# A change to a kernel

A Trainium2 kernel in raw Bass. Each change is traced through the code before it is run; then its result is given, and at the end why.

## The inputs

From the reference program:

~~~python
D_MODEL = 1024
BATCH = 1
SEQ = 256
DEPTH = 2
CHUNK = 64
N_MIXERS = 2
HEAD_SIZE = 64
N_HEADS = D_MODEL // HEAD_SIZE
D_FF = 4 * D_MODEL
CONV_WIDTH = 3
D_DECAY_LORA = 64
D_AAA_LORA = 64
D_MV_LORA = 32
D_GATE_LORA = 160
N_CONV_LAYERS = (DEPTH + 1) // 2
N_RWKV_LAYERS = DEPTH // 2
N_VRES = max(N_RWKV_LAYERS - 1, 0)
N_MOD = 6
NORM_EPS = 1e-6
GN_EPS = 64e-5
Q_BLOCK = 128
HEAD_DIM = 64
A_HEADS = D_MODEL // HEAD_DIM
A_KV_HEADS = 4
IDX_HEADS = 8
IDX_DIM = 64
TOPK_MAX = 256
B_HEADS = D_MODEL // HEAD_DIM
D_FF_2 = 4 * D_MODEL
ROPE_THETA = 10000.0
EPS = 1e-6
N_A = DEPTH // 2
N_B = DEPTH - N_A
A_Q = A_HEADS * HEAD_DIM
A_KV = A_KV_HEADS * HEAD_DIM
A_QI = IDX_HEADS * IDX_DIM
A_IN = A_Q + 2 * A_KV + A_QI + IDX_DIM + IDX_HEADS
A_SPLITS = [A_Q, A_Q + A_KV, A_Q + 2 * A_KV, A_Q + 2 * A_KV + A_QI, A_Q + 2 * A_KV + A_QI + IDX_DIM]
B_QK = B_HEADS * HEAD_DIM
B_KV_IN = 2 * B_QK + B_HEADS
_drawn_inputs = setup_inputs
def setup_inputs(seed=0):
    out = dict(first_inputs(seed))
    for name, value in second_inputs(seed + 1).items():
        if name != "x":
            out[name + "_2"] = value
    return out
def setup_inputs(seed=0):
    import zlib
    import numpy as np
    out = dict(_drawn_inputs(seed))
    spreads = {}
    factors = {'rw_w1': 6.603,
     'rw_w2': 5.769,
     'rw_a0': 2.797,
     'rw_a1': 3.127,
     'rw_a2': 2.884,
     'rw_ln_w': 2.964,
     'rw_ln_b': 4.306,
     'g_kv_2': 29.45,
     'g_attn_b_2': 28.976,
     'g_mlp_2': 4.816,
     'g_final_2': 30.468}
    for name, (base, spread) in spreads.items():
        noise = np.random.default_rng([zlib.crc32(name.encode()), seed]).standard_normal(out[name].shape)
        drawn = base * np.exp(spread * noise) if base else spread * noise
        out[name] = __import__('jax').numpy.asarray(drawn.astype(out[name].dtype))
    for name, factor in factors.items():
        out[name] = (out[name] * factor).astype(out[name].dtype)
    return out
~~~

## The kernel

This version passes the check below. Parts that the changes do not touch are left out, as marked.

~~~python
from contextlib import ExitStack
import concourse.bass as bass
import numpy as np
from concourse import mybir
ALU = mybir.AluOpType
ACT = mybir.ActivationFunctionType
F32 = mybir.dt.float32
F32R = mybir.dt.float32r
AX_X = mybir.AxisListType.X
P = 128
SEQ = 256
D = 1024
KT = D // P
QT = SEQ // P
FF = 4 * D
GROUPS = FF // D
# ... lines 17 to 21 left out
UC = 256
UPD = D // UC
# ... lines 24 to 26 left out
RD, RA, RG = 64, 64, 160
# ... lines 28 to 32 left out
VEC_ADA_B, VEC_NORM_G, VEC_CONV_W, VEC_MU = 0, 96, 128, 152
VEC_W0, VEC_A0, VEC_KK, VEC_KA, VEC_RK, VEC_LNW, VEC_LNB = 200, 208, 216, 224, 232, 240, 248
VEC_C, VEC_FINAL, VEC_GA, VEC_GKV, VEC_GB, VEC_GMLP, VEC_GFIN = 256, 264, 272, 280, 288, 296, 312
N_VEC = 320
# ... lines 37 to 41 left out
CONST_COLS, CONST_AT = {}, [0]
# ... lines 43 to 82 left out
def build(nc, A, out):
    with ExitStack() as ctx:
        sems = {}
        def sem(name):
            if name not in sems:
                sems[name] = ctx.enter_context(nc.semaphore(name))
            return sems[name]
# ... lines 90 to 95 left out
        def at(name, shape, off, dt=F32):
            return nc.alloc_sbuf_tensor_at(name, shape, dt, offset=off)
        def new(name, shape, dt=F32):
            return at(name, shape, here(4 * int(np.prod(shape[1:]))), dt)
        FM = [P, KT, SEQ]
        FMB = 4 * KT * SEQ
        NSTAGE = 4
# ... lines 103 to 106 left out
        act_off = [here(FMB) for _ in range(4)]
        h_hi, h_lo, z_hi, z_lo = (at(n, FM, o, F32R) for n, o in zip(("h_hi", "h_lo", "z_hi", "z_lo"), act_off))
        tmp_off = top[0]
        tmp = new("tmp", FM)
        sq = new("sq", FM)
        r_off = [here(FMB) for _ in range(6)]
        scr_off = here(26 * 1024)
        part_cols = [CONST_AT[i + 1] - CONST_AT[i] for i in range(3)]
        const_off = [here(4 * part_cols[0])]
        const_off += [here(4 * max(part_cols[1:]))] * 2
        const = [at(f"const{i}", [P, n], o) for i, (n, o) in enumerate(zip(part_cols, const_off))]
        vecT = new("vecT", [P, N_VEC])
        mods = [new(f"mod{i}", [P, 48]) for i in range(2)]
# ... lines 120 to 125 stand in the diff
            return const[i][:, lo - CONST_AT[i]:hi - CONST_AT[i]]
        ident, mean_w, ones_w, head_ones, head_mean, rot_w = (c_(n) for n in ("ident", "mean", "ones", "head_ones", "head_mean", "rot"))
        level_t = c_("level_t").rearrange("p (j q) -> p j q", j=6)
        admit, causal = c_("admit"), c_("causal")
        PACK = P + SEQ
        KEYS = (P, SEQ)
# ... lines 132 to 141 stand in the diff
        PADT = SEQ + 2
        u_pad = at("u_pad", [P, KT, PADT], scr_off)
# ... lines 144 to 146 left out
        RW = [at(f"rw{i}", FM, r_off[i]) for i in range(6)]
# ... lines 148 to 154 left out
        lora_in_w, lora_in_a, lora_in_g = rw_c, rw_a, rw_v
# ... lines 156 to 210 left out
        acc = [ctx.enter_context(nc.psum_tensor(f"acc{i}", [P, 2, SEQ], F32)) for i in range(4)]
        un = [ctx.enter_context(nc.psum_tensor(f"un{i}", [P, 2, SEQ], F32)) for i in range(2)]
        stat_ps = ctx.enter_context(nc.psum_tensor("stat_ps", [P, 2, SEQ], F32))
        misc = ctx.enter_context(nc.psum_tensor("misc", [P, 2, SEQ], F32))
# ... lines 215 to 230 left out
        def cols(w, c0, n=UC, r0=0):
            return [(0, n, w[r0:r0 + D, c0:c0 + n].rearrange("(t p) n -> p t n", p=P))]
# ... lines 233 to 249 left out
        U_CONV_IN = add_dense(A["conv_w_in"][0], 3 * D)
        U_CONV_OUT = add_dense(A["conv_w_out"][0], D)
        U_MLP = [add_mlp(A["mlp_w1"][0], A["mlp_w2"][0])]
# ... lines 253 to 277 left out
        NU = len(units)
# ... lines 279 to 294 left out
        N_CONV, N_MLP0, N_RW, N_MLP1, N_FIN1, N_A, N_MLP2, N_B, N_MLP3, N_OUT = range(10)
        N_MLP = [N_MLP0, N_MLP1, N_MLP2, N_MLP3]
        H_BASE = {N_CONV: 0, N_MLP0: 8, N_MLP1: 16, N_A: 24, N_MLP2: 32, N_B: 40, "B_q": 48, N_MLP3: 56}
        H_ODD_ON_POOL = [H_BASE[n] for n in (N_A, N_MLP2, N_B, N_MLP3)]
        ROPE_USE = (0, 1, 2, 3, 5, 6, 7, 8)
        ROPE_KI, ROPE_QI, ROPE_K, ROPE_Q, N_ROPE = 0, 1, 3, 4, 8
        const_in, const_b_in, x_loaded, vec_loaded, lora_loaded, bf_loaded = (sem(n) for n in ("const_in", "const_b_in", "x_loaded", "vec_loaded", "lora_loaded", "bf_loaded"))
        landed = [sem(f"unit_landed{i}") for i in range(NSTAGE)]
        hi_made, lo_made, unit_done, un_free = (sem(n) for n in ("hi_made", "lo_made", "unit_done", "un_free"))
# ... lines 304 to 319 stand in the diff
            wkv_prepare += [("t1", j, 0), ("t1", j, 1), ("dx", j, 0), ("dx", j, 1)]
        WKV_CHAIN_AFTER = (0, 1, 2, 4, 6, 8, 10, 12, 14, 16, 18, 20)
        wkv_chain = [(step, c, c // 2) for c in range(CHUNKS) for step in ("rhs", "u", "sy")]
        WKV_STEPS = []
        for n, step in enumerate(wkv_prepare):
# ... lines 325 to 332 left out
        def wkv_steps(p):
            for step, j, h in WKV_STEPS:
                chain_step = step in ("rhs", "u", "sy")
# ... lines 336 to 358 stand in the diff
                    sp.dma_start(lora1[:, :, RD:RD + RA], A["rw_a1"][0].rearrange("(t p) n -> p t n", p=P)).then_inc(lora_loaded, 16)
                    sp.dma_start(lora1[:, :, RD + RA:], A["rw_g1"][0].rearrange("(t p) n -> p t n", p=P)).then_inc(lora_loaded, 16)
                    sp.dma_start(lora_w2[0:RD, :], A["rw_w2"][0]).then_inc(lora_loaded, 16)
                    sp.dma_start(lora_w2[RD:RD + RA, :], A["rw_a2"][0]).then_inc(lora_loaded, 16)
                    sp.dma_start(lora_g2a[:, :], A["rw_g2"][0, 0:P, :]).then_inc(lora_loaded, 16)
                    sp.dma_start(lora_g2b[:, :], A["rw_g2"][0, P:RG, :]).then_inc(lora_loaded, 16)
                if u == U_MLP[1] + UPD:
                    sp.wait_ge(sem("x_ready"), 8 * N_MLP1 + 8)
                    sp.dma_start(const[2][:], A["const_table"][:, CONST_AT[2]:]).then_inc(const_b_in, 16)
# ... lines 368 to 379 stand in the diff
            sp.dma_start(out_v, out_tok[:]).then_inc(sem("stored"), 16)
            sp.wait_ge(sem("stored"), 16)
        tp_done, x_ready = sem("tp_done"), sem("x_ready")
        sq_ready, stat_done, log_done, ms_ready, root_ready = (sem(n) for n in ("sq_ready", "stat_done", "log_done", "ms_ready", "root_ready"))
# ... lines 384 to 400 left out
        f_abs, f_exp, f_one, f_log, f_ready, f_bcast, cumk_ready, cumq_ready = (
# ... lines 402 to 411 stand in the diff
            chain = sem("pool_chain")
            count = [0]
            def link(ins):
# ... lines 415 to 454 stand in the diff
            for m in (b_bd, k_bd, v_bd, ar[0], ar[1]):
                ins = G.memset(m[:], 0.0)
# ... lines 457 to 474 left out
            def build_ar(p):
# ... lines 476 to 485 left out
                G.tensor_tensor(m[:, :, P:P + CHUNK], in_chunks(rw_r, p, 0, P), wc, ALU.mult).then_inc(sem("built"), 1)
            def gate_products(p):
                spread = lambda vec: vecT[:, vec + p:vec + p + 1].to_broadcast([P, SEQ])
                link(G.tensor_tensor(rw_c[:, p, :], rw_r[:, p, :], rw_k[:, p, :], ALU.mult))
                G.tensor_tensor(rw_c[:, p, :], rw_c[:, p, :], spread(VEC_RK), ALU.mult).then_inc(rk_ready, 1)
                if p == 0:
                    pool.wait_ge(lora2_out, 20)
# ... lines 493 to 498 stand in the diff
                        pool.wait_ge(sem("inv_ready"), 12 * p + 2)
                    else:
                        pool.wait_ge(sem("t1_done"), 10 * p + 2 * (j - 2))
                    G.tensor_tensor(n_m[(j - 1) % 2][:], n_t[:], level_t[:, j, :].unsqueeze(1).to_broadcast([P, CHUNKS, P]), ALU.mult)\
# ... lines 503 to 509 left out
            for step, j in GROUP_POOL:
                if step == "weigh":
                    pool.wait_ge(yc_ready, j + 1)
                    t = slice(*GN_GROUPS[j])
                    G.tensor_tensor(rw_k[:, t, :], y_wkv[:, t, :], rw_k[:, t, :], ALU.mult).then_inc(weighed, 1)
                elif step == "gate":
                    pool.wait_ge(bonus_shifted, j + 1)
                    t = slice(2 * j, 2 * j + 2)
                    G.tensor_tensor(rw_v[:, t, :], rw_v[:, t, :], g_wkv[:, t, :], ALU.mult).then_inc(bonus_gated, 1)
                else:
# ... lines 520 to 522 left out
                    G.tensor_tensor(rw_k[:, t, :], rw_k[:, t, :], rw_v[:, t, :], ALU.add).then_inc(group_done, 1)
            def odd_lows(n):
                for k in range(1, KT, 2):
                    pool.wait_ge(h_hi_made, H_BASE[n] + k + 1)
                    G.tensor_tensor(h_lo[:, k, :], tmp[:, k, :], h_hi[:, k, :].bitcast(F32), ALU.subtract).then_inc(h_odd_made, 1)
# ... lines 528 to 551 left out
        def _(act):
            A_ = nc.scalar.activation
            def split_half(u, s):
# ... lines 555 to 562 left out
                A_(w_hi[u % 2][:, half, 0:n], stage[u % NSTAGE][:, half, 0:n], ACT.Copy).then_inc(hi_made, 1)
            def split(u):
                split_half(u, 0)
                split_half(u, 1)
            chain = sem("act_chain")
            count = [0]
            def link(ins):
                count[0] += 1
                ins.then_inc(chain, 1)
                act.wait_ge(chain, count[0])
# ... lines 573 to 592 left out
            def norm_root(n):
                act.wait_ge(stat_done, n + 1)
                A_(rstd[:, 1, :], stat_ps[:, 0, :], ACT.Ln, bias=eps_norm).then_inc(log_done, 1)
                act.wait_ge(log_done, n + 1)
                A_(rstd[:, 2, :], rstd[:, 1, :], ACT.Exp, scale=-0.5).then_inc(root_ready, 1)
            def norm_split(base, hi, shift):
                for t in range(KT):
                    act.wait_ge(normed, base + t + 1)
                    if shift is None:
                        A_(hi[:, t, :], tmp[:, t, :], ACT.Copy).then_inc(h_hi_made, 1)
                    else:
                        A_(hi[:, t, :], tmp[:, t, :], ACT.Identity, bias=shift[:, t:t + 1]).then_inc(h_hi_made, 1)
            def z_split(zc, j):
                act.wait_ge(zf_ready, zf_count(zc))
                A_(z_hi[:, 2 * j:2 * j + 2, :], zf[zc % 2][:], ACT.Copy).then_inc(z_hi_made, 1)
            def evac(u, v, dst, scale=1.0):
                act.wait_ge(unit_done, u + 1)
                A_(dst, un[v % 2][:], ACT.Copy, scale=scale).then_inc(un_free, 1)
            def mlp(m, n_next):
                u, v, zc = U_MLP[m], V_MLP[m], Z_MLP[m]
                for g in range(GROUPS):
                    for j in range(UPD):
# ... lines 615 to 617 left out
                        if j < UPD - 1:
                            split(uu + 2)
                            z_split(zc + UPD * g + j, j)
                        else:
# ... lines 622 to 639 stand in the diff
                    evac(U_CONV_IN + j, V_CONV + j, dst)
# ... lines 641 to 647 stand in the diff
            def mix_split(m):
                act.wait_ge(mix_ready, m + 1)
                A_(mix_dst[m // KT][:, m % KT, :], mixf[:, m % 4, :], ACT.Copy).then_inc(mix_hi, 1)
            for t in range(KT + 2):
                if t < KT:
                    act.wait_ge(hs_normed, t + 1)
                    A_(tmp[:, t, :], tmp[:, t, :], ACT.Identity, bias=mods[1][:, t:t + 1]).then_inc(hs_shifted, 1)
# ... lines 655 to 658 left out
            def wkv_build(p):
# ... lines 660 to 669 left out
                A_(v_bd[HD:P, :, CHUNK:P], v[HD:P], ACT.Copy).then_inc(v_built, 1)
            def lora1_outs(n):
# ... lines 672 to 674 left out
                if n == 0:
                    A_(lora_h[0:RD, 0, :], acc[0][0:RD, 0, :], ACT.Tanh).then_inc(lora1_out, 1)
                elif n == 1:
                    A_(lora_h[RD:RD + RA, 1, :], acc[1][RD:RD + RA, 0, :], ACT.Copy).then_inc(lora1_out, 1)
                else:
                    A_(lora_h[:, 2, :], acc[2][:, 0, :], ACT.Sigmoid).then_inc(lora1_out, 1)
                    A_(lora_h[0:RG - P, 3, :], acc[3][0:RG - P, 0, :], ACT.Sigmoid).then_inc(lora1_out, 1)
            def lora2_outs(which):
                dst, vec = ((rw_a, VEC_A0), (rw_c, VEC_W0))[which]
                for t in range(KT):
                    if t % 2 == 0:
                        act.wait_ge(lora2_done, 4 * which + t // 2 + 1)
                    A_(dst[:, t, :], acc[t // 2][:, t % 2, :], ACT.Sigmoid, bias=vecT[:, vec + t:vec + t + 1]).then_inc(lora2_out, 1)
            for j in range(12):
                dst = (rw_k, rw_r, rw_v)[j // 4]
# ... lines 690 to 863 left out
        def _(dve):
# ... lines 865 to 867 left out
            def link(ins):
                count[0] += 1
                ins.then_inc(chain, 1)
                dve.wait_ge(chain, count[0])
# ... lines 872 to 879 left out
            def split(u):
                split_half(u, 0)
                split_half(u, 1)
# ... lines 883 to 893 left out
            def norm_split(base, g, shift, hi, lo):
                for t in range(KT + 2):
                    if t < KT:
                        if base == H_BASE["B_q"] and t % 2:
                            dve.wait_ge(h_odd_made, KT // 2 * H_ODD_ON_POOL.index(H_BASE[N_B]) + t // 2 + 1)
                        norm_mul(tmp, t, g).then_inc(normed, 1)
                    if t >= 2 and base in H_ODD_ON_POOL:
                        if t % 2 == 0:
                            k = t - 2
                            dve.wait_ge(h_hi_made, base + k + 1)
                            V.tensor_tensor(lo[:, k, :], tmp[:, k, :], hi[:, k, :].bitcast(F32), ALU.subtract).then_inc(h_lo_made, 2)
                    elif t >= 2:
                        k = t - 2
                        dve.wait_ge(h_hi_made, base + k + 1)
                        if shift is None:
                            ins = V.tensor_tensor(lo[:, k, :], tmp[:, k, :], hi[:, k, :].bitcast(F32), ALU.subtract)
                        else:
                            ins = V.scalar_tensor_tensor(out=lo[:, k, :], in0=tmp[:, k, :], scalar=shift[:, k:k + 1],
                                                         in1=hi[:, k, :].bitcast(F32), op0=ALU.add, op1=ALU.subtract)
                        ins.then_inc(h_lo_made, 1)
# ... lines 914 to 933 left out
            def mlp(m, gate):
                u, v, zc = U_MLP[m], V_MLP[m], Z_MLP[m]
                for g in range(GROUPS):
                    for j in range(UPD):
                        uu = u + 2 * UPD * g + j
                        k = zc + UPD * g + j
                        dve.wait_ge(relu_ready, 4 * GROUPS * m + UPD * g + j + 1)
# ... lines 941 to 944 left out
                        if j < UPD - 1:
                            split(uu + 2)
                            z_split(k, j)
                        else:
# ... lines 949 to 961 stand in the diff
            V.tensor_copy(vecT[:], flat(un[0])[:, 0:N_VEC]).then_inc(un_free, 1)
# ... lines 963 to 965 left out
            dve.wait_ge(silu_e, 1)
# ... lines 967 to 1014 stand in the diff
                if j < 8:
                    split(U_CONV_IN + j + 2)
                else:
                    k = j - 8
                    t0 = 2 * k
                    dve.wait_ge(unit_done, U_CONV_IN + j + 1)
# ... lines 1021 to 1030 left out
                                                         op0=ALU.mult, op1=ALU.add)
                        link(ins)
# ... lines 1033 to 1050 stand in the diff
                c = VEC_MU + 8 * which + t
                return V.scalar_tensor_tensor(out=dst, in0=sq[:, t, :], scalar=vecT[:, c:c + 1], in1=tmp[:, t, :], op0=ALU.mult, op1=ALU.add)
            mix_dst = ((h_hi, h_lo), (z_hi, z_lo), (h_hi, h_lo))
# ... lines 1054 to 1058 left out
            def mix_low(m):
                hi, lo = mix_dst[m // KT]
                if m == KT:
# ... lines 1062 to 1068 stand in the diff
                if 1 <= t <= KT:
                    k = t - 1
# ... lines 1071 to 1075 left out
            def mixes(m0, m1):
                for m in range(m0, m1 + 2):
                    if m < m1:
# ... lines 1079 to 1085 stand in the diff
                if j == 4:
                    dve.wait_ge(unit_done, U_RWK + 4)
                    mixes(2 * KT, 3 * KT)
                split(U_RWK + j + 2)
# ... lines 1090 to 1096 left out
                if j == 6:
                    for k in range(4):
                        dve.wait_ge(ss_done, k + 1)
                        V.tensor_scalar(tmp[:, 2 * k:2 * k + 2, :], acc[k][:], 1e-24, None, ALU.max).then_inc(ss_ready, 1)
# ... lines 1101 to 1105 left out
                if j == 8:
                    link(V.scalar_tensor_tensor(out=tmp[:], in0=tmp[:], scalar=-3.0, in1=sq[:], op0=ALU.add, op1=ALU.mult))
# ... lines 1108 to 1113 stand in the diff
                    for t in range(KT):
                        ins = V.tensor_scalar(tmp[:, t, :], rw_a[:, t, :], -1.0, vecT[:, VEC_KA + t:VEC_KA + t + 1], ALU.add, ALU.mult)
# ... lines 1116 to 1138 left out
            for slot in range(PAIRS + 1):
                for n, (step, p, j, h) in enumerate(wkv_steps(slot)):
                    half, half2 = slice(2 * h, 2 * h + 2), slice(2 * P * h, 2 * P * (h + 1))
                    xt = inv_t[p % 2]
                    if step == "gram":
# ... lines 1144 to 1146 left out
                        V.tensor_tensor(n_t[:, half, :], raw_n, bc4(c_("before"), 2), ALU.mult)
                        V.tensor_tensor(n_m[0][:, half, :], raw_n, bc4(level_t[:, 1, :], 2), ALU.mult)
                        link(V.tensor_tensor(lrb_t[p % 2][:, half, :], acc[h][:, :, P:P + CHUNK], bc4(c_("upto"), 2), ALU.mult))
                        V.tensor_tensor(xt[:, half, :], xt[:, half, :], bc4(ident, 2), ALU.add).then_inc(inv_ready, 1)
                    elif step == "tok":
                        raw_k = acc[2 + h]
                        V.tensor_tensor(lak_t[p % 2][:, half, :], raw_k[:, :, 0:P], bc4(c_("before"), 2), ALU.mult)
# ... lines 1154 to 1161 left out
                    elif step == "sy":
                        c = j
                        last = w_end[:, p, c:c + 1]
                        if c < CHUNKS - 1:
# ... lines 1166 to 1170 left out
                            if c == 0:
                                V.tensor_scalar(state[0][:], stat_ps[:, 0, 0:P], last, None, ALU.mult).then_inc(state_ready, 1)
# ... lines 1173 to 1241 left out
            def scores(qt):
                dst = score[:, QUERY[qt]]
# ... lines 1244 to 1318 left out
            for t in range(KT):
                norm_mul(tmp, t, vecT[:, VEC_GFIN:VEC_GFIN + KT]).then_inc(normed, 1)
# ... lines 1321 to 1325 left out
        def _(pe):
            MM = nc.tensor.matmul
# ... lines 1328 to 1351 left out
            def sum_squares(n, t):
                pe.wait_ge(sq_ready, 8 * n + t + 1)
# ... lines 1354 to 1359 stand in the diff
            def norm_stats(n):
                for t in range(KT):
                    sum_squares(n, t)
            def keep_warm(v, n):
                free_bank(v)
                for _ in range(n):
                    MM(flat(un[v % 2]), ident, const[0][:, 0:2 * SEQ], start=True, stop=True)
# ... lines 1367 to 1372 stand in the diff
                sum_squares(n, KT - 2)
                sum_squares(n, KT - 1)
            def h_ready(base):
                def ready(kt):
                    if kt % 2 and base in H_ODD_ON_POOL:
                        pe.wait_ge(h_odd_made, KT // 2 * H_ODD_ON_POOL.index(base) + kt // 2 + 1)
                    else:
                        pe.wait_ge(h_lo_made, base + kt + 1)
# ... lines 1381 to 1401 stand in the diff
                ins = nc.tensor.transpose(flat0[:, P * i:P * i + n], vec_in[0:n, i, :], ident[0:n, 0:n])
            ins.then_inc(tp_done, 1)
            pe.wait_ge(x_loaded, 16)
            for j in range(4):
# ... lines 1406 to 1409 left out
                for m in range(2):
# ... lines 1411 to 1446 stand in the diff
                pe.wait_ge(lora_mixed, n + 1)
                c0 = (0, RD, RD + RA)[n]
                outs = ((acc[0][0:RD, 0, :], c0, RD),), ((acc[1][RD:RD + RA, 0, :], c0, RA),), ((acc[2][:, 0, :], c0, P), (acc[3][0:RG - P, 0, :], c0 + P, RG - P))
                for out_, c, m in outs[n]:
                    for t in range(KT):
                        ins = MM(out_, lora1[:, t, c:c + m], (lora_in_w, lora_in_a, lora_in_g)[n][:, t, :], start=(t == 0), stop=(t == KT - 1))
# ... lines 1453 to 1466 left out
            for j in range(12):
                free_bank(V_RKV + j)
                unit(U_RWK + j, un[(V_RKV + j) % 2], ((h_hi, h_lo), (z_hi, z_lo), (h_hi, h_lo))[j // 4],
# ... lines 1470 to 1472 left out
                if 7 <= j <= 8:
# ... lines 1474 to 1479 stand in the diff
                            ins = MM(acc[k][:, m, :], head_ones, tmp[:, 2 * k + m, :], start=True, stop=True)
# ... lines 1481 to 1591 left out
            def attention(kind, k_of, v_of):
                b = HEADS * kind
                for i in range(-3, HEADS + 1):
# ... lines 1595 to 1604 left out
                    if 0 <= i < HEADS:
# ... lines 1606 to 1609 left out
                        dst = flat((stat_ps, misc)[i % 2])
# ... lines 1611 to 1732 left out
~~~

## The check

Each version is built for the chip and then run in the instruction-level simulator with its race detector on. The run must end, and the outputs must be finite and agree with the reference within bounds. A version can fail by a data race, a semaphore race, a deadlock, NaN or inf, wrong values, a read of memory that it has not written, or a refusal by the build. The simulator fills memory that was never written with NaN and refuses most reads of bytes that still belong to an earlier tile.

## Change 1, to the kernel above

~~~diff
--- before.py
+++ after.py
@@ -120,6 +120,7 @@
         gain = new("gain", [P, 4, KT])
         small = new("small", [P, 64])
         rstd = new("rstd", [P, 3, SEQ])
+        c_rep = new("c_rep", [P, KT, 32])
         def c_(name):
             lo, hi = CONST_COLS[name]
             i = max(i for i in range(3) if CONST_AT[i] <= lo)
@@ -132,10 +133,9 @@
         QUERY = (slice(0, P), slice(P, PACK))
         x_in = at("x_in", [P, QT, D], scr_off)
         vec_in = at("vec_in", [P, 3, P], scr_off + 8192)
-        ada_acc = at("ada_acc", [P, 6 * D], r_off[0])
-        ada_first = [at(f"ada_first{i}", [P, KT, UC], o) for i, o in enumerate(act_off + [tmp_off] + r_off[3:6])]
-        ada_dve = ada_first[6]
-        ada_pool = [ada_first[5], ada_first[7]]
+        ada_off = act_off + [tmp_off] + r_off[0:5]
+        ada_buf = [at(f"ada_buf{i}", [P, 2, D], o) for i, o in enumerate(ada_off)]
+        ada_row = [at(f"ada_row{i}", [P, 2 * P], r_off[5] + 1024 * i) for i in range(2)]
         c_silu = small[:, 0:8]
         eps_norm, eps_group = small[:, 32:33], small[:, 33:34]
         b_gate = at("b_gate", FM, scr_off + 16 * 1024)
@@ -304,16 +304,32 @@
         VEC_DMAS = 2
         def freed(v):
             return v + 1 if v < V_X else v - 3
-        N_ADA = 6 * D // UC
+        ADA_SETS = 12
+        ADA_PIECES = 4
+        N_ADA = ADA_SETS * ADA_PIECES
         ADA_FIRST = 8
-        ADA_PE = (2, 7)
-        ADA_ORDER = (2, 0, 1, 3, 4, 7, 5, 6)
-        ADA_DVE = (1, 3, 5) + tuple(range(9, 20, 2)) + tuple(range(N_ADA + 2, 2 * N_ADA, 3))
-        ADA_POOL = tuple(a for a in range(2 * N_ADA) if a not in ADA_DVE + ADA_PE)
-        def ada_cols(a):
-            return cols(A["ada_w"][a // N_ADA], a % N_ADA * UC)[0][2]
-        def ada_count(units_of, a_end):
-            return sum(a < a_end for a in units_of)
+        ADA_ONCE, ADA_RING = 5, 5
+        def ada_slot(k):
+            return k if k < ADA_ONCE else ADA_ONCE + (k - ADA_ONCE) % ADA_RING
+        def ada_landing(k):
+            return (k - ADA_FIRST) // ADA_RING + 1
+        def ada_src(k):
+            s, q = k // ADA_PIECES, k % ADA_PIECES
+            w = A["ada_w"][s // 6]
+            return w[2 * P * q:2 * P * (q + 1), D * (s % 6):D * (s % 6 + 1)].rearrange("(t p) n -> p t n", p=P)
+        def ada_after(slot):
+            return ADA_FIRST + slot if ADA_FIRST + slot < N_ADA else None
+        def ada_set_copied_at(slot):
+            return slot // 4 + 2 if slot % 4 == 3 and slot // 4 + 2 < ADA_SETS else None
+        def ada_set_turned_at(slot):
+            return ada_set_copied_at(slot - 1) if slot else None
+        def ada_set_added_at(slot):
+            return ada_set_copied_at(slot - 2) if slot > 1 else None
+        S_CONV, S_OUT, S_MLP = 0, 12, 16
+        def ada_sums(s):
+            return acc[0] if s == 1 else misc
+        def ada_turns(s):
+            return acc[1] if s == 1 else stat_ps
         WKV_LEVELS = range(1, 6)
         wkv_prepare = [("gram", 0, 0), ("gram", 0, 1), ("tok", 0, 0), ("tok", 0, 1), ("x1", 0, 0), ("x1", 0, 1)]
         for j in WKV_LEVELS:
@@ -336,23 +352,28 @@
                 if 0 <= p - chain_step < PAIRS:
                     yield step, p - chain_step, j, h
         block = ctx.enter_context(nc.Block())
+        ada_first_landed = [sem(f"ada_first_landed{i}") for i in range(ADA_FIRST)]
+        ada_landed = [sem(f"ada_landed{i}") for i in range(ADA_RING)]
+        ada_used, ada_copied, ada_turned, ada_added = (sem(n) for n in ("ada_used", "ada_copied", "ada_turned", "ada_added"))
+        const_mid_in = sem("const_mid_in")
         @block.sync
         def _(sp):
             sp.dma_start(vec_in[:, 0:2, :], A["vec_table"][0:2 * P].rearrange("(t r) q -> r t q", r=P)).then_inc(vec_loaded, 16)
             sp.dma_start(vec_in[0:N_VEC - 2 * P, 2, :], A["vec_table"][2 * P:]).then_inc(vec_loaded, 16)
-            for i in range(2):
-                sp.dma_start(const[i][:], A["const_table"][:, CONST_AT[i]:CONST_AT[i + 1]]).then_inc(const_in, 16)
+            sp.dma_start(const[0][:], A["const_table"][:, CONST_AT[0]:CONST_AT[1]]).then_inc(const_in, 16)
             sp.dma_start(x_in[:], A["x"][0].rearrange("(a p) d -> p a d", p=P)).then_inc(x_loaded, 16)
-            for a in range(ADA_FIRST):
-                sp.dma_start(ada_first[a][:], ada_cols(a)).then_inc(sem(f"ada_first_landed{a}"), 16)
-            ada_at = [U_CONV_IN + NSTAGE] + [U_CONV_IN + 2 * k + 8 for k in range(5)] + [U_MLP[0] + 1] +\
-                [U_MLP[0] + 8 * g + d + 7 for g in range(GROUPS) for d in (UPD, UPD + 2)][:-1]
             def load_unit(u):
                 if u >= NSTAGE:
                     sp.wait_ge(lo_made, 2 * (u - NSTAGE + 1))
                 for lo, hi, src in units[u]:
                     sp.dma_start(stage[u % NSTAGE][:, :, lo:hi], src).then_inc(landed[u % NSTAGE], 32 // len(units[u]))
-            for u in range(NU):
+            for k in range(ADA_FIRST):
+                if k == ADA_FIRST - 1:
+                    load_unit(0)
+                sp.dma_start(ada_buf[ada_slot(k)][:], ada_src(k)).then_inc(ada_first_landed[k], 16)
+            for u in range(1, NU):
+                if u == U_MLP[0] + 8:
+                    sp.dma_start(const[1][:], A["const_table"][:, CONST_AT[1]:CONST_AT[2]]).then_inc(sem("const_mid_in"), 16)
                 if u == U_RWK + NSTAGE:
                     sp.wait_ge(sem("x_ready"), 8 * N_RW + 8)
                     sp.dma_start(lora1[:, :, 0:RD], A["rw_w1"][0].rearrange("(t p) n -> p t n", p=P)).then_inc(lora_loaded, 16)
@@ -368,12 +389,6 @@
                 if u == U_F:
                     sp.wait_ge(sem("x_ready"), 8 * N_MLP2 + 8)
                     sp.dma_start(b_f[:], A["b_f_2"].rearrange("(h a) -> h a", a=1)).then_inc(bf_loaded, 16)
-                if u in ada_at:
-                    k = ada_at.index(u) + ada_count(ADA_DVE, ADA_FIRST)
-                    if u == ada_at[0]:
-                        sp.wait_ge(sem("ada_summed_pe"), 1)
-                    sp.wait_ge(sem("ada_dve_done"), k)
-                    sp.dma_start(ada_dve[:], ada_cols(ADA_DVE[k])).then_inc(sem("ada_dve_landed"), 16)
                 load_unit(u)
             out_v = out[0].rearrange("(a p) d -> p a d", p=P)
             sp.wait_ge(un_free, freed(V_OUT + 3))
@@ -402,10 +417,7 @@
             sem(n) for n in ("f_abs", "f_exp", "f_one", "f_log", "f_ready", "f_bcast", "cumk_ready", "cumq_ready"))
         qk_done, max_ready, exp_done, sum_ready, p0_ready, p1_ready, pt_done, pt_out, pv_done = (
             sem(n) for n in ("qk_done", "max_ready", "exp_done", "sum_ready", "p0_ready", "p1_ready", "pt_done", "pt_out", "pv_done"))
-        silu_e, silu_ready, ada_summed_pe = sem("silu_e"), sem("silu_ready"), sem("ada_summed_pe")
-        ada_first_landed = [sem(f"ada_first_landed{a}") for a in range(ADA_FIRST)]
-        ada_pool_landed = [sem(f"ada_pool_landed{i}") for i in range(2)]
-        ada_dve_landed, ada_dve_done, ada_pool_done, ada_summed = (sem(n) for n in ("ada_dve_landed", "ada_dve_done", "ada_pool_done", "ada_summed"))
+        silu_e, silu_ready, rep_ready = sem("silu_e"), sem("silu_ready"), sem("rep_ready")
         @block.gpsimd
         def _(pool):
             G = nc.gpsimd
@@ -415,40 +427,18 @@
                 count[0] += 1
                 ins.then_inc(chain, 1)
                 pool.wait_ge(chain, count[0])
-            n_first = ada_count(ADA_POOL, ADA_FIRST)
-            def load_ada(k):
-                pool.dma_start(ada_pool[k % 2][:], ada_cols(ADA_POOL[k])).then_inc(ada_pool_landed[k % 2], 16)
-            pool.wait_ge(sem("silu_ready"), 1)
-            for k, a in enumerate(ADA_POOL):
-                if k < n_first:
-                    pool.wait_ge(ada_first_landed[a], 16)
-                    w = ada_first[a]
-                else:
-                    if a >= N_ADA > ADA_POOL[k - 1]:
-                        pool.wait_ge(ada_summed, 4)
-                    pool.wait_ge(ada_pool_landed[k % 2], 16 * ((k - n_first) // 2 + 1))
-                    w = ada_pool[k % 2]
-                link(G.tensor_tensor(w[:], w[:], c_silu.unsqueeze(2).to_broadcast([P, KT, UC]), ALU.mult))
-                link(G.tensor_tensor(w[:, 0:4, :], w[:, 0:4, :], w[:, 4:8, :], ALU.add))
-                link(G.tensor_tensor(w[:, 0:2, :], w[:, 0:2, :], w[:, 2:4, :], ALU.add))
-                G.tensor_tensor(ada_acc[:, a % N_ADA * UC:(a % N_ADA + 1) * UC], w[:, 0, :], w[:, 1, :], ALU.add).then_inc(ada_pool_done, 1)
-                if k == n_first - 1:
-                    pool.wait_ge(ada_pool_done, n_first)
-                    pool.wait_ge(ada_dve_done, ada_count(ADA_DVE, ADA_FIRST))
-                    pool.wait_ge(ada_summed_pe, 1)
-                    load_ada(n_first)
-                    load_ada(n_first + 1)
-                elif n_first <= k and k + 2 < len(ADA_POOL):
-                    pool.wait_ge(ada_pool_done, k + 1)
-                    load_ada(k + 2)
+            for k in range(ADA_FIRST, N_ADA):
+                if k == ADA_FIRST:
+                    pool.wait_ge(ada_first_landed[k - 1], 16)
+                if k >= ADA_ONCE + ADA_RING:
+                    pool.wait_ge(ada_used, k - ADA_RING + 1)
+                pool.dma_start(ada_buf[ada_slot(k)][:], ada_src(k)).then_inc(ada_landed[ada_slot(k) - ADA_ONCE], 16)
             for m in range(KT):
                 pool.wait_ge(mix_hi, m + 1)
                 G.tensor_tensor(h_lo[:, m, :], mixf[:, m % 4, :], h_hi[:, m, :].bitcast(F32), ALU.subtract).then_inc(mix_lo, 1)
             pool.wait_ge(sem("xx_ready"), KT)
             for dst, which in ((lora_in_w, 1), (lora_in_a, 4), (lora_in_g, 5)):
                 mu = vecT[:, VEC_MU + 8 * which:VEC_MU + 8 * which + 8].unsqueeze(2).to_broadcast([P, KT, SEQ])
-                if dst is lora_in_g:
-                    pool.wait_ge(sem("ada_summed_pe"), 6)
                 link(G.tensor_tensor(dst[:], sq[:], mu, ALU.mult))
                 G.tensor_tensor(dst[:], dst[:], tmp[:], ALU.add).then_inc(sem("lora_mixed"), 1)
             pool.wait_ge(sem("lora2_done"), 8)
@@ -493,6 +483,7 @@
                 G.tensor_tensor(rw_k[:, p, :], g_wkv[:, p, :], spread(VEC_LNW), ALU.mult).then_inc(sem("gate_weighed"), 1)
             build_bk(0)
             build_ar(0)
+            pool.wait_ge(const_mid_in, 16)
             for p in range(PAIRS):
                 for j in WKV_LEVELS[1:]:
                     if j == 2:
@@ -622,18 +613,31 @@
                             split_half(uu + 2, 0)
                             z_split(zc + UPD * g + j, j)
                             split_half(uu + 2, 1)
+                            if m == 0:
+                                copy_set(ada_set_copied_at(S_MLP + 2 * UPD * g + j))
                     if g < GROUPS - 1:
                         for j in range(UPD):
                             split(u + 2 * UPD * g + UPD + j + 2)
+                        if m == 0:
+                            copy_set(ada_set_copied_at(S_MLP + 2 * UPD * g + 2 * UPD - 1))
                     else:
                         last_splits(u + 2 * UPD * g + UPD, n_next)
+            def copy_set(s):
+                if s is None:
+                    return
+                act.wait_ge(ada_used, ADA_PIECES * (s + 1))
+                if s >= 2:
+                    act.wait_ge(ada_turned, s - 1)
+                A_(ada_row[s % 2][:], ada_sums(s)[:, s % 2, :], ACT.Copy).then_inc(ada_copied, 1)
             load_tables(6)
             act.wait_ge(un_free, freed(V_VEC))
             A_(small[:, 8:16], vecT[:, VEC_C:VEC_C + KT], ACT.Exp, scale=-1.0).then_inc(silu_e, 1)
             norm_stats(N_CONV)
+            copy_set(0)
             split(0)
+            copy_set(1)
+            norm_split(H_BASE[N_CONV], h_hi, mods[0][:, 0:8])
             split(1)
-            norm_split(H_BASE[N_CONV], h_hi, mods[0][:, 0:8])
             for j in range(12):
                 if j < 8:
                     dst = (b_gate if j < 4 else tmp)[:, 2 * (j % 4):2 * (j % 4) + 2, :]
@@ -641,7 +645,9 @@
                 split(U_CONV_IN + j + 2)
                 if j >= 8:
                     z_split(Z_CONV + j - 8, j - 8)
+                copy_set(ada_set_copied_at(S_CONV + j))
             last_splits(U_CONV_OUT, N_MLP0)
+            copy_set(ada_set_copied_at(S_OUT + UPD - 1))
             norm_split(H_BASE[N_MLP0], h_hi, mods[0][:, 24:32])
             mlp(0, N_RW)
             mix_dst = (h_hi, z_hi, h_hi)
@@ -949,13 +955,15 @@
                             split_half(uu + 2, 0)
                             z_split(k, j)
                             split_half(uu + 2, 1)
+                        if m == 0:
+                            add_set(ada_set_added_at(S_MLP + 2 * UPD * g + j))
                     for j in range(UPD):
                         if g < GROUPS - 1:
                             split(u + 2 * UPD * g + UPD + j + 2)
                         else:
                             last_residuals(u + 2 * UPD * g + UPD, gate, j)
-                        if m == 0 and j in (0, 2):
-                            ada()
+                        if m == 0:
+                            add_set(ada_set_added_at(S_MLP + 2 * UPD * g + UPD + j))
             V.memset(eps_norm, NORM_EPS)
             V.memset(eps_group, GN_EPS)
             dve.wait_ge(tp_done, 1)
@@ -967,48 +975,32 @@
             link(V.tensor_scalar(small[:, 16:24], small[:, 8:16], 1.0, None, ALU.add))
             link(V.reciprocal(small[:, 24:32], small[:, 16:24]))
             V.tensor_tensor(c_silu, vecT[:, VEC_C:VEC_C + KT], small[:, 24:32], ALU.mult).then_inc(silu_ready, 1)
+            dve.wait_ge(silu_ready, 1)
+            V.tensor_copy(c_rep[:], c_silu.unsqueeze(2).to_broadcast([P, KT, 32])).then_inc(rep_ready, 1)
             for j in range(2, 4):
                 dve.wait_ge(tp_done, 2 + j)
                 V.tensor_copy(x[:, 2 * j:2 * j + 2, :], un[(V_X + j) % 2][:]).then_inc(x_ready, 2)
-            dve.wait_ge(silu_ready, 1)
-            ada_done = [0]
-            def ada():
-                k = ada_done[0]
-                ada_done[0] += 1
-                a = ADA_DVE[k]
-                if a < ADA_FIRST:
-                    dve.wait_ge(ada_first_landed[a], 16)
-                    w = ada_first[a]
-                else:
-                    dve.wait_ge(ada_dve_landed, 16 * (k + 1 - ada_count(ADA_DVE, ADA_FIRST)))
-                    w = ada_dve
-                    if a >= N_ADA > ADA_DVE[k - 1]:
-                        dve.wait_ge(ada_summed, 4)
-                dst = ada_acc[:, a % N_ADA * UC:(a % N_ADA + 1) * UC]
-                link(V.tensor_scalar(dst, w[:, 0, :], c_silu[:, 0:1], None, ALU.mult))
-                for t in range(1, KT):
-                    ins = V.scalar_tensor_tensor(out=dst, in0=w[:, t, :], scalar=c_silu[:, t:t + 1], in1=dst, op0=ALU.mult, op1=ALU.add)
-                    if t < KT - 1:
-                        link(ins)
-                ins.then_inc(ada_dve_done, 1)
-            def mod_out(layer, c0, c1, k):
-                dve.wait_ge(ada_summed_pe, k)
-                V.tensor_tensor(mods[layer][:, c0:c1], misc[:, 0, c0:c1], vecT[:, VEC_ADA_B + 48 * layer + c0:VEC_ADA_B + 48 * layer + c1],
-                                ALU.add).then_inc(ada_summed, 1)
-                dve.wait_ge(ada_summed, k)
+            def add_set(s):
+                if s is None:
+                    return
+                dve.wait_ge(ada_turned, s + 1)
+                by_block = lambda m: m.rearrange("p (j b) -> p j b", b=2)
+                turned = ada_turns(s)[:, s % 2, :].rearrange("p (b j r) -> p j b r", b=2, r=32)[:, :, :, 0]
+                c0 = 8 * (s % 6)
+                V.tensor_tensor(by_block(mods[s // 6][:, c0:c0 + 8]), turned, by_block(vecT[:, VEC_ADA_B + 8 * s:VEC_ADA_B + 8 * s + 8]),
+                                ALU.add).then_inc(ada_added, 1)
+                dve.wait_ge(ada_added, s + 1)
             def mod_gain(layer, sub):
                 link(V.scalar_tensor_tensor(out=gain[:, 2 * layer + sub, :], in0=mods[layer][:, 24 * sub + 8:24 * sub + 16], scalar=1.0,
                                             in1=vecT[:, VEC_NORM_G + 8 * (2 * layer + sub):VEC_NORM_G + 8 * (2 * layer + sub) + 8],
                                             op0=ALU.add, op1=ALU.mult))
-            ada()
             norm_stats(N_CONV)
-            for _ in range(1, ada_count(ADA_DVE, ADA_FIRST)):
-                ada()
             split(0)
-            split(1)
-            mod_out(0, 0, 16, 1)
+            add_set(0)
+            add_set(1)
             mod_gain(0, 0)
             norm_split(H_BASE[N_CONV], gain[:, 0, :], mods[0][:, 0:8], h_hi, h_lo)
+            split(1)
             link(V.memset(u_pad[:, :, 0:2], 0.0))
             conv_w = [vecT[:, VEC_CONV_W + 8 * k:VEC_CONV_W + 8 * k + 8] for k in range(3)]
             for j in range(12):
@@ -1033,18 +1025,14 @@
                     V.tensor_tensor(zf[(Z_CONV + k) % 2][:], conv_y[:], b_gate[:, t0:t0 + 2, :], ALU.mult).then_inc(zf_ready, 1)
                     split(U_CONV_IN + j + 2)
                     z_split(Z_CONV + k, k)
-                if j % 2:
-                    ada()
-            mod_out(0, 16, 24, 2)
+                add_set(ada_set_added_at(S_CONV + j))
             for j in range(UPD):
                 last_residuals(U_CONV_OUT, mods[0][:, 16:24], j)
+                add_set(ada_set_added_at(S_OUT + j))
             norm_stats(N_MLP0)
-            mod_out(0, 24, 40, 3)
             mod_gain(0, 1)
             norm_split(H_BASE[N_MLP0], gain[:, 1, :], mods[0][:, 24:32], h_hi, h_lo)
-            mod_out(0, 40, 48, 4)
             mlp(0, mods[0][:, 40:48])
-            mod_out(1, 0, 24, 5)
             mod_gain(1, 0)
             norm_stats(N_RW)
             def mix(dst, t, which):
@@ -1062,7 +1050,6 @@
                     dve.wait_ge(mix_lo, KT)
                 dve.wait_ge(mix_hi, m + 1)
                 V.tensor_tensor(lo[:, m % KT, :], mixf[:, m % 4, :], hi[:, m % KT, :].bitcast(F32), ALU.subtract).then_inc(mix_lo, 1)
-            dve.wait_ge(ada_pool_done, len(ADA_POOL))
             for t in range(KT + 1):
                 if t < KT:
                     norm_mul(tmp, t, gain[:, 2, :]).then_inc(hs_normed, 1)
@@ -1079,7 +1066,6 @@
                         mix_in(m)
                     if m - 2 >= m0:
                         mix_low(m - 2)
-            mod_out(1, 24, 48, 6)
             mod_gain(1, 1)
             mixes(KT, 2 * KT)
             for j in range(12):
@@ -1108,6 +1094,7 @@
                     link(V.scalar_tensor_tensor(out=rw_kk[:], in0=rw_kk[:], scalar=0.5, in1=tmp[:], op0=ALU.mult, op1=ALU.mult))
                 if j == 9:
                     dve.wait_ge(lora2_out, 16)
+                    dve.wait_ge(const_mid_in, 16)
                     for t in range(KT):
                         ins = V.tensor_tensor_scan(rw_c[:, t, :], c_("resets"), rw_c[:, t, :], 0.0, ALU.mult, ALU.add)
                     ins.then_inc(cum_ready, 1)
@@ -1354,6 +1341,8 @@
                 if t == 0 and n:
                     pe.wait_ge(ms_ready, n)
                     pe.wait_ge(root_ready, n)
+                if t == 0 and n == N_MLP0:
+                    pe.wait_ge(ada_added, 5)
                 ins = MM(stat_ps[:, 0, :], mean_w, sq[:, t, :], start=(t == 0), stop=(t == KT - 1))
                 if t == KT - 1:
                     ins.then_inc(stat_done, 1)
@@ -1367,6 +1356,8 @@
             def last_units(u, n, ready, first=True):
                 for j in range(UPD):
                     unit(u + j, acc[j], (z_hi, z_lo), ready if j == 0 else None, first=first)
+                    if u == U_CONV_OUT:
+                        ada_piece(S_OUT + j)
                     if j:
                         sum_squares(n, 2 * j - 2)
                         sum_squares(n, 2 * j - 1)
@@ -1381,21 +1372,53 @@
                 return ready
             def z_ready(zc):
                 return lambda kt: pe.wait_ge(z_lo_made, zc + kt // 2 + 1) if kt % 2 == 0 else None
+            def ada_products(k):
+                s, q = k // ADA_PIECES, k % ADA_PIECES
+                if k < ADA_FIRST:
+                    pe.wait_ge(ada_first_landed[k], 16)
+                else:
+                    pe.wait_ge(ada_landed[ada_slot(k) - ADA_ONCE], 16 * ada_landing(k))
+                if k == 0:
+                    pe.wait_ge(rep_ready, 1)
+                if q == 0 and s >= 2:
+                    pe.wait_ge(ada_copied, s)
+                for t in range(2):
+                    for j in range(4):
+                        ins = MM(ada_sums(s)[32 * j:32 * j + 32, s % 2, :], c_rep[:, 2 * q + t, :], ada_buf[ada_slot(k)][:, t, 2 * P * j:2 * P * (j + 1)],
+                                 start=(q == 0 and t == 0), stop=(q == ADA_PIECES - 1 and t == 1), skip_group_check=True)
+                ins.then_inc(ada_used, 1)
+            def turn_set(s):
+                pe.wait_ge(ada_copied, s + 1)
+                if s in (0, 5):
+                    pe.wait_ge(ms_ready, 1 + s // 5)
+                    pe.wait_ge(root_ready, 1 + s // 5)
+                if s >= 2:
+                    pe.wait_ge(ada_added, s)
+                for b in range(2):
+                    ins = nc.tensor.transpose(ada_turns(s)[:, s % 2, P * b:P * b + P], ada_row[s % 2][:, P * b:P * b + P], ident)
+                ins.then_inc(ada_turned, 1)
+            def ada_piece(slot):
+                if ada_after(slot) is not None:
+                    ada_products(ada_after(slot))
+                if ada_set_turned_at(slot) is not None:
+                    turn_set(ada_set_turned_at(slot))
             def mlp(m, n, n_next):
                 u, v, zc = U_MLP[m], V_MLP[m], Z_MLP[m]
                 for g in range(GROUPS):
                     for j in range(UPD):
                         free_bank(v + UPD * g + j)
                         unit(u + 2 * UPD * g + j, un[(v + j) % 2], (h_hi, h_lo), h_ready(H_BASE[n]) if g == 0 and j == 0 else None)
+                        if m == 0:
+                            ada_piece(S_MLP + 2 * UPD * g + j)
                     if g == GROUPS - 1:
-                        if m == 0:
-                            ada_sum(0, 24, 5)
                         last_units(u + 2 * UPD * g + UPD, n_next, z_ready(zc + UPD * g), first=False)
                         continue
                     for j in range(UPD):
                         unit(u + 2 * UPD * g + UPD + j, acc[j], (z_hi, z_lo), z_ready(zc + UPD * g) if j == 0 else None,
                              first=(g == 0), last=False)
-            pe.wait_ge(const_in, 32)
+                        if m == 0:
+                            ada_piece(S_MLP + 2 * UPD * g + UPD + j)
+            pe.wait_ge(const_in, 16)
             pe.wait_ge(vec_loaded, 16 * VEC_DMAS)
             flat0 = flat(un[0])
             for i, n in enumerate((P, P, N_VEC - 2 * P)):
@@ -1411,36 +1434,17 @@
                     for a in range(QT):
                         ins = nc.tensor.transpose(un[(V_X + j) % 2][:, m, P * a:P * a + P], x_in[:, a, P * (2 * j + m):P * (2 * j + m) + P], ident)
                 ins.then_inc(tp_done, 1)
-            def ada_sum(c0, c1, k):
-                if k > 1:
-                    pe.wait_ge(ada_summed, k - 1)
-                per = UC // P
-                for c in (range(c0, c1) if k > 1 else [per * a + m for a in ADA_ORDER for m in range(per)]):
-                    a = (N_ADA if k >= 5 else 0) + c * P // UC
-                    if a in ADA_PE:
-                        pe.wait_ge(silu_ready, 1)
-                        pe.wait_ge(ada_first_landed[a], 16)
-                        for t in range(KT):
-                            ins = MM(misc[:, 0, c:c + 1], ada_first[a][:, t, c * P % UC:c * P % UC + P], c_silu[:, t:t + 1],
-                                     start=(t == 0), stop=(t == KT - 1))
-                        continue
-                    if c * P % UC == 0:
-                        a_end = a + 1
-                        pe.wait_ge(ada_dve_done, ada_count(ADA_DVE, a_end))
-                        pe.wait_ge(ada_pool_done, ada_count(ADA_POOL, a_end))
-                    ins = MM(misc[:, 0, c:c + 1], ada_acc[:, P * c:P * c + P], ones_w[:, 0:1], start=True, stop=True)
-                ins.then_inc(ada_summed_pe, 1)
             norm_stats(N_CONV)
-            ada_sum(0, 16, 1)
+            for k in range(ADA_FIRST):
+                ada_products(k)
+            turn_set(0)
+            turn_set(1)
             for j in range(12):
                 free_bank(V_CONV + j)
                 unit(U_CONV_IN + j, un[(V_CONV + j) % 2], (h_hi, h_lo), h_ready(H_BASE[N_CONV]) if j == 0 else None)
-            ada_sum(16, 24, 2)
+                ada_piece(S_CONV + j)
             last_units(U_CONV_OUT, N_MLP0, z_ready(Z_CONV))
-            ada_sum(24, 40, 3)
-            ada_sum(40, 48, 4)
             mlp(0, N_MLP0, N_RW)
-            ada_sum(24, 48, 6)
             def lora1_products(n):
                 if n == 0:
                     pe.wait_ge(lora_loaded, 16 * 7)
@@ -1474,6 +1478,7 @@
                     lora2_products(j - 7)
                 if j == 6:
                     pe.wait_ge(lora1_out, 4)
+                    pe.wait_ge(const_mid_in, 16)
                     for k in range(4):
                         pe.wait_ge(kksq_ready, k + 1)
                         for m in range(2):
~~~

### Trace

1. Hunks in order.
 - Allocation: adds `c_rep` [P,8,32], 1 KiB. `ada_buf` has 10 slots of 8 KiB (four act, tmp, `r_off[0:5]`); `ada_row` is 2 x 1 KiB at `r_off[5]`.
 - Helpers: 12 sets of 4 pieces, ring of 5, slot schedule, PSUM choice (`misc`/`acc[0]` sums, `stat_ps`/`acc[1]` turns).
 - SP: only `const[0]` loads first; 8 pieces; `const[1]` at `U_MLP[0] + 8` with `const_mid_in`; old ada loads dropped.
 - Pool: only DMAs for pieces 8..47, and a later `const_mid_in` wait.
 - ACT: `copy_set`; `split(1)` moves after `norm_split`.
 - DVE: `c_rep`, `add_set`; `ada`, `mod_out` and their waits removed.
 - PE: `ada_products`, `turn_set`, `ada_piece`, a wait in `sum_squares`, `const_in` 16.

2. Ring loads. k=0..4 use slots 0..4, k=5,6,7 use slots 5,6,7, k=8,9 use 8,9, k=10 returns to slot 5. Does a landing count match? Ring index 3 gets k=8, then 13, 18; `ada_landing` gives 1, 2, 3. Index 0 gets k=10 first, landing (10-8)//5+1 = 1. For k=47, slot 5+42%5=7, index 2, gets 12,17,...,47: eighth; (39)//5+1 = 8. Pool waits `ada_used >= k-4`: k=10 needs 6, so piece 5 in slot 5 is read; k=47 needs 43, so piece 42 is read. Piece k-5 was itself waited for at its full landing, so two DMAs never share a ring semaphore in flight. The Trainium skill's DMA warning about shared semaphores is met.

3. Bytes. A piece is 2*1024*4 = 8192, exactly FMB = 4*8*256. The old version already occupied the act, tmp and r regions through this phase. `c_rep` adds 1 KiB; the total cannot be formed from the printed lines.

4. First writers over pieces 0..4. ACT writes `h_hi` in `norm_split` after `copy_set(1)` waits `ada_used >= 8`. DVE writes tmp after `add_set(1)` waits `ada_turned >= 2`, which PE issues after all eight pieces. Later writes to z buffers follow. Closed.

5. Arithmetic. Piece q, t holds weight rows (2q+t)*128+p and multiplies `c_rep[:, 2*q + t, :]`, the matching column of `c_silu`. Output partitions 32j..32j+31 all hold columns 256j..256j+255. The transpose of block b puts column 256j+128b+p at partition p, position 128b+32j+r. The view `(b j r) -> p j b r` at r=0 goes to column 2j+b of `mods`. That is channel block 2j+b. Bias offset 8*s equals 48*layer+8*(s%6): s=6 gives 48. Values agree.

6. Is the matmul legal? Stationary is [128,32], moving [128,256], output [32,256] at partition 0/32/64/96. These are SBUF operands into one PSUM bank; the skill's TensorE page allows column tiles at those starts. Different column tiles may share a bank.

7. Written bits. `start` at q=0, t=0 clears the bank in one quadrant only, which is why each j has its own start. The other seven matmuls per quadrant add. Set 3's start clears bits of set 2's finished half, but not the data. No other printed user touches `misc` in this phase; set 1 in `acc[0]` runs pieces 4..7 back to back.

8. Bank conflict in `misc`: can PE write half 1 while ACT reads half 0? At q=0, s>=2 PE waits `ada_copied >= s`, so set s-1 has been copied out. Set 1 uses `acc[0]` while set 0 is copied from `misc`. Closed.

9. `ada_row` reuse: `copy_set(s)` waits `ada_turned >= s-1`, so set s-2 is transposed. For s=11 that is 10. Closed.

10. `stat_ps` is shared with the norms. Turn 0 waits `ms_ready`, `root_ready` 1. Turns 2, 3, 4 occur at slots 4, 8, 12, each after `ada_added >= s`. Slot 12 is `last_units` j=0, before the first `sum_squares` at j=1. Can that `sum_squares` overwrite or collide with DVE's read of set 4? It waits `ada_added >= 5`. DVE adds set 4 at slot 13, after residual j=1, whose unit PE issued earlier, so there is no cycle. No turn falls at slots 13..15, so the accumulation is not cut. Turn 5 at slot 16 waits both norm semaphores at 2.

11. The next norm, N_RW, has no `ada_added` wait. Turn 11 is at slot 40 (g=3, j=0), DVE adds it at slot 41 (g=3, j=1) and waits `ada_added` 12. `last_residuals` comes only in the following DVE loop, and the squares depend on those residuals. PE's `sq_ready` wait is thus behind the read. Closed.

12. Set schedule on all engines. Copies: slots 3, 7, 11, 15, 19, 23, 27, 31, 35, 39 for sets 2..11. ACT's calls are conv j=3,7,11; then 15; then 19+8g and 23+8g; g=3's 43 gives 12, hence None. Adds: 5, 9 in conv, 13 in out, 17, 21, ..., 41. Piece 47 is at slot 39. Every set is served once, in order.

13. Deadlock? Slot 4: `ada_products(12)` needs `ada_copied` 3. ACT reaches copy 2 after `split(U_CONV_IN + 5)`, which needs unit 3, done. Slot 16: piece 24 needs copy 5, placed after `last_splits`; PE's slot 15 and the remaining sums wait for no copy of set 5. Slot 20: piece 28 needs copy 6, after `split_half(u+5)`, needing unit 3 of that group. Slot 24: copy 7 follows a split needing the slot 23 unit. The last add before each turn (e.g. set 5 at slot 17 before turn 6 at 20) is reachable. At the start, `c_rep` depends on `silu_e`, on DVE and, through `tp_done`, on transposes that PE issued earlier. `split(1)` after `norm_split` is awaited by PE's second unit, on which neither norm split depends.

14. Consumers of mods: sets 0, 1 precede `mod_gain(0, 0)`; set 2 (slot 5) precedes conv residuals; sets 3, 4 (slots 9, 13) precede `mod_gain(0, 1)`; set 5 (slot 17) precedes the g=3 residuals; sets 6..11 end at slot 41, before `mod_gain(1, 0)` and `mod_gain(1, 1)`.

15. Region r afterwards. Removed waits: `ada_pool_done`, `ada_summed_pe` 6. DVE now enters the RWKV phase behind `ada_turned` 12; PE finishes matmuls in program order, so all buffer reads are over. Pool writes `lora_in_*` only after `xx_ready`, behind that DVE progress. Closed.

16. Late constants. `mean_w` and `ident` must lie outside part 1, since part 2 overwrites it and norms still need `mean_w`. PE waits `const_mid_in` before `head_ones`, DVE before `resets`, Pool before `level_t`; DVE's `before`/`upto` come after its wait. SP issues the load without a wait into space no printed early tile uses. `build_ar` and ACT's hidden lines could read constants; those lines are left out.

17. Same-engine hazards: `c_rep` reads `c_silu` after `silu_ready` is waited; `add_set` waits its own increment before `mod_gain` reads. Both close.

18. No fault was found. The riskiest new access is the norm sum into `stat_ps` while set 4's transpose awaits its read, closed by `pe.wait_ge(ada_added, 5)`. Residual doubt is the 1 KiB of space and hidden constant readers. The forecast is a pass.

Verdict before the run: it passes the check (chance of passing: 83 in 100).

### Result

The version passed the check. It also gave the right result on a Trainium2 chip.

## Why change 1 passed

A near version failed with a data race:

~~~text
PsumBankConflict: PSUM bank conflict (core 0): PE WRITE(misc) and the earlier Activation READ(misc) both use PSUM bank 7, partitions 0-31, and nothing orders them: the earlier instruction is Activation instruction #12 and engine PE is only synchronized with Activation instructions through #9.
Prior Instruction I-1103 : ACT Activation wait:S[ada_used]>=4 out=[dt.float32@ada_row0_86_set:[[256, 128], [1, 256]]] in=[dt.float32@misc_set:[[512, 128], [1, 256]], 0, 1, 0] func=ActivationFunctionType.Copy  update:S[ada_copied]++1
[cut]
~~~

From that version to this one (the hunks that bear on the fault; 2 others are left out):

~~~diff
--- before.py
+++ after.py
@@ -327,4 +327,8 @@
             return ada_set_copied_at(slot - 2) if slot > 1 else None
         S_CONV, S_OUT, S_MLP = 0, 12, 16
+        def ada_sums(s):
+            return acc[0] if s == 1 else misc
+        def ada_turns(s):
+            return acc[1] if s == 1 else stat_ps
         WKV_LEVELS = range(1, 6)
         wkv_prepare = [("gram", 0, 0), ("gram", 0, 1), ("tok", 0, 0), ("tok", 0, 1), ("x1", 0, 0), ("x1", 0, 1)]
@@ -625,5 +629,5 @@
                 if s >= 2:
                     act.wait_ge(ada_turned, s - 1)
-                A_(ada_row[s % 2][:], misc[:, s % 2, :], ACT.Copy).then_inc(ada_copied, 1)
+                A_(ada_row[s % 2][:], ada_sums(s)[:, s % 2, :], ACT.Copy).then_inc(ada_copied, 1)
             load_tables(6)
             act.wait_ge(un_free, freed(V_VEC))
@@ -1376,19 +1382,19 @@
                     pe.wait_ge(rep_ready, 1)
                 if q == 0 and s >= 2:
-                    pe.wait_ge(ada_copied, s - 1)
+                    pe.wait_ge(ada_copied, s)
                 for t in range(2):
                     for j in range(4):
-                        ins = MM(misc[32 * j:32 * j + 32, s % 2, :], c_rep[:, 2 * q + t, :], ada_buf[ada_slot(k)][:, t, 2 * P * j:2 * P * (j + 1)],
+                        ins = MM(ada_sums(s)[32 * j:32 * j + 32, s % 2, :], c_rep[:, 2 * q + t, :], ada_buf[ada_slot(k)][:, t, 2 * P * j:2 * P * (j + 1)],
                                  start=(q == 0 and t == 0), stop=(q == ADA_PIECES - 1 and t == 1), skip_group_check=True)
                 ins.then_inc(ada_used, 1)
             def turn_set(s):
                 pe.wait_ge(ada_copied, s + 1)
-                if s == 0:
-                    pe.wait_ge(ms_ready, 1)
-                    pe.wait_ge(root_ready, 1)
+                if s in (0, 5):
+                    pe.wait_ge(ms_ready, 1 + s // 5)
+                    pe.wait_ge(root_ready, 1 + s // 5)
                 if s >= 2:
-                    pe.wait_ge(ada_added, s - 1)
+                    pe.wait_ge(ada_added, s)
                 for b in range(2):
-                    ins = nc.tensor.transpose(stat_ps[:, s % 2, P * b:P * b + P], ada_row[s % 2][:, P * b:P * b + P], ident)
+                    ins = nc.tensor.transpose(ada_turns(s)[:, s % 2, P * b:P * b + P], ada_row[s % 2][:, P * b:P * b + P], ident)
                 ins.then_inc(ada_turned, 1)
             def ada_piece(slot):
~~~

The weakest place is PE writing one half of a PSUM bank while another engine reads the other half; a different half is still the same bank. Here `return acc[0] if s == 1 else misc` gives set 1 its own bank, so pieces 4 to 7 can follow pieces 0 to 3 with no wait. From set 2 on, `pe.wait_ge(ada_copied, s)` means sets 0 to s-1 have been copied out.

The near version wrote every set to `misc[..., s % 2, :]`, with no wait for set 1. Its message shows ACT copying set 0 (`wait:S[ada_used]>=4`, `ada_row0`) against a PE write of `misc`, partitions 0-31, unordered. The PE instruction is not named. It must be one of set 1's products: the copy itself waits for all of set 0's, and set 2 and later already waited for at least one copy. The old `pe.wait_ge(ada_copied, s - 1)` did not itself cover set s-1's copy either (for set 2, `turn_set(1)` before it does), a conflict that no run shows.

The rule is in both the message and the Trainium skill's PSUM page: two engines on one bank and quadrant must be ordered, whatever the columns. The same discipline covers the turned rows, through `ada_turns`, `pe.wait_ge(ada_added, s)` and the wait for 5 before the N_MLP0 sums.

The trace in hindsight. The forecast was right. Step 8 decided it: it asked about halves of `misc` and closed the question with `acc[0]` for set 1 and the wait of s copies. Steps 10 and 11 did the same for `stat_ps`.

Step 3 left the space total open and step 16 rested on left-out constant readers and layout; the pass settles that the build fits and that the simulator found no unordered reader. Step 13 rested partly on hidden waits inside the split helpers; the pass shows no deadlock. The chip result was right too. Step 18 ranked the `stat_ps` sum as riskiest, whereas the near version's run failed at `misc`, which step 8 had closed.

To carry over. When successive PE results alternate between halves of one PSUM bank, check that every PE write waits for the other engine's read of the previous half, including the first sets that a condition such as `s >= 2` exempts, or that those sets use another bank.
